# A change to a kernel

A Trainium2 kernel in Tile. Each change is traced through the code before it is run; then its result is given, and at the end why.

## The inputs

From the reference program:

~~~python
D_MODEL = 2048
BATCH = 1
SEQ = 256
DEPTH = 2
D_MIX = D_MODEL
EPS = 1e-6
SWA_HEAD_DIM = 64
SWA_HEADS = D_MIX // 2 // SWA_HEAD_DIM
SWA_KV_HEADS = 4
SWA_GROUP = SWA_HEADS // SWA_KV_HEADS
SWA_WIDTH = SWA_HEADS * SWA_HEAD_DIM
SWA_KV_WIDTH = SWA_KV_HEADS * SWA_HEAD_DIM
WINDOW = 128
ROT_DIM = SWA_HEAD_DIM // 4
ROPE_THETA = 500000.0
SG_WIDTH = D_MIX // 4
SG_GROUPS = 8
SG_GROUP_DIM = SG_WIDTH // SG_GROUPS
SG_CHUNK = 128
GLA_HEADS = 4
GLA_WIDTH = D_MIX // 4
GLA_DV = GLA_WIDTH // GLA_HEADS
GLA_DK = GLA_DV // 2
GLA_KEY_WIDTH = GLA_HEADS * GLA_DK
GLA_GATE_RANK = 16
GLA_GATE_TAU = 16.0
GLA_CHUNK = 64
IN_SIZES = (SWA_WIDTH, SWA_KV_WIDTH, SWA_KV_WIDTH,
            SG_WIDTH, SG_WIDTH,
            GLA_KEY_WIDTH, GLA_KEY_WIDTH, GLA_WIDTH,
            GLA_GATE_RANK,
            D_MIX)
IN_PROJ_WIDTH = SWA_WIDTH + 2 * SWA_KV_WIDTH + 2 * SG_WIDTH + 2 * GLA_KEY_WIDTH + GLA_WIDTH + GLA_GATE_RANK + D_MIX
CHUNK = 64
Q_BLOCK = 128
HA = 8
HB = 4
def setup_inputs(seed=0):
    out = dict(first_inputs(seed))
    for name, value in second_inputs(seed + 1).items():
        if name != "x":
            out[name + "_2"] = value
    return out
def setup_inputs(seed=0):
    import zlib
    import numpy as np
    out = dict(_drawn_inputs(seed))
    spreads = {}
    factors = {'swa_sinks': 7.861,
     'sg_ln_g': 6.328,
     'sg_ln_b': 8.0,
     'gla_b_gate': 3.141,
     'gla_norm_g': 2.973,
     'attn_norm_2': 3.655,
     'q_a_norm_2': 8.0,
     'kv_a_norm_2': 8.0,
     'lambda_q1_2': 7.929,
     'lambda_q2_2': 3.064,
     'lambda_k2_2': 3.648,
     'diff_subln_2': 5.616,
     'rel_bias_2': 7.268,
     'final_norm_2': 2.797}
    for name, (base, spread) in spreads.items():
        noise = np.random.default_rng([zlib.crc32(name.encode()), seed]).standard_normal(out[name].shape)
        drawn = base * np.exp(spread * noise) if base else spread * noise
        out[name] = __import__('jax').numpy.asarray(drawn.astype(out[name].dtype))
    for name, factor in factors.items():
        out[name] = (out[name] * factor).astype(out[name].dtype)
    return out
~~~

## The kernel

This version passes the check below. Parts that the changes do not touch are left out, as marked.

~~~python
import itertools
import math
from contextlib import ExitStack
import numpy as np
import concourse.bass as bass
import concourse.tile as tile
from concourse import mybir
from concourse._compat import with_exitstack
F32 = mybir.dt.float32
F32R = mybir.dt.float32r
I32 = mybir.dt.int32
U32 = mybir.dt.uint32
AF = mybir.ActivationFunctionType
ALU = mybir.AluOpType
AX = mybir.AxisListType
PSUM = bass.MemoryType.PSUM
ADD, SUB, MUL, MAX, MIN = ALU.add, ALU.subtract, ALU.mult, ALU.max, ALU.min
P = 128
S = 256
D = 2048
KT = D // P
DEPTH = 2
N1 = DEPTH
N2 = DEPTH
EPS = 1e-6
NEG = -1e30
DFF = 4 * D
C_ID, C_REV, C_ONE = 0, 128, 256
C_INV = 384
C_MISC = C_INV + 8
C_SWA = C_MISC + 8
C_CS = C_SWA + 256
C_LEV = C_CS + 128
C_CUM = C_LEV + 6 * 128
C_TAIL = C_CUM + 128
C_GM = C_TAIL + 128
C_MASK = C_GM + 7 * 128
C_MREV = C_MASK + 256
C_ALIBI = C_MREV + 256
C_END = C_ALIBI + 1024
# ... lines 41 to 87 left out
):
    nc = tc.nc
    V, A, PE, G = nc.vector, nc.scalar, nc.tensor, nc.gpsimd
    const = ctx.enter_context(tc.tile_pool(name="const", bufs=1))
    wp = ctx.enter_context(tc.tile_pool(name="wp", bufs=3))
    ring = ctx.enter_context(tc.tile_pool(name="ring", bufs=1))
    half = ctx.enter_context(tc.tile_pool(name="half", bufs=5))
    gacc = ctx.enter_context(tc.tile_pool(name="gacc", bufs=1))
    dr = ctx.enter_context(tc.tile_pool(name="dr", bufs=1, space=bass.MemoryType.DRAM))
    sm = ctx.enter_context(tc.tile_pool(name="sm", bufs=36))
    mm = ctx.enter_context(tc.tile_pool(name="mm", bufs=3, space=PSUM))
    aux = ctx.enter_context(tc.tile_pool(name="aux", bufs=4, space=PSUM))
    fin = ctx.enter_context(tc.tile_pool(name="fin", bufs=1, space=PSUM))
    uid = itertools.count()
    BUFS = {"act": 42, "pr": 6, "s": 4, "pT": 3, "y": 4, "k": 6}
    def tm(tag, shape=(P, 512), dt=F32):
        return ring.tile(list(shape), dt, tag=tag, bufs=BUFS[tag], name=f"{tag}{next(uid)}")
    def act_tile():
        return tm("act", (P, 2, S), F32R)
    def small(n=16):
        return sm.tile([P, 16], F32, tag="s", name=f"s{next(uid)}")[:, :n]
    def half_tile():
        return half.tile([P, S], F32, tag="h", name=f"h{next(uid)}")
    def gate_load(t, on):
        V.tensor_copy(out=t[0:1, 0:1], in_=on)
    def bank(pool=None, shape=(P, 512)):
        pool = pool or aux
        return pool.tile(list(shape), F32, tag="b", name=f"b{next(uid)}")
    C_RES = C_SWA
    cs = const.tile([P, C_RES], F32, name="cs")
    nc.sync.dma_start(out=cs, in_=cst[:, :C_RES])
    ident = cs[:, C_ID:C_ID + P]
# ... lines 120 to 122 left out
    junk = const.tile([P, 512], mybir.dt.bfloat16, name="junk")
    X = [[None] * 4 for _ in range(2)]
    def x_load(src, on=None):
        for n in range(4):
            for t in range(2):
                X[t][n] = tm("act")
                if on is not None:
                    gate_load(X[t][n], on)
                nc.sync.dma_start(out=X[t][n], in_=src[t * P:(t + 1) * P, n * 512:(n + 1) * 512])
    fm = const.tile([P, 3 * P], F32, name="fm")
# ... lines 133 to 146 left out
        V.tensor_copy(out=fm[:, g * P:g * P + n], in_=pb[:, :n])
    def both(name, ap):
        return [(name, l) for l in range(DEPTH)], ap.rearrange("l (r p) -> (l r) p", p=P)
    fm_load(0, [(["c"], c.rearrange("l (r p) -> (l r) p", p=P))])
    def fill_fm(on):
        fm_load(1, [both("bmod", b_mod), both("gpre", g_pre)], on)
        fm_load(2, [both("gpost", g_post), both("an", attn_norm_2), both("mn", mlp_norm_2), both("qn", q_a_norm_2),
                    both("kvn", kv_a_norm_2)], on)
    def fv(name, k0=0, n=1):
        o = fmap[name] + k0
        return fm[:, o:o + n]
    sc = const.tile([P, KT], F32, name="sc")
    A.activation(out=sc, in_=fv("c", 0, KT), func=AF.Silu)
    sink_bc = const.tile([P, DEPTH, 16], F32, name="sink_bc")
    def gain_row(ap):
        o = const.tile([P, P], F32, tag="gain", name=f"gain{next(uid)}")
        nc.sync.dma_start(out=o, in_=ap.partition_broadcast(P))
        return o
    sgb = const.tile([P, DEPTH, 8], F32, name="sgb")
    def fill_vectors():
        nc.gpsimd.dma_start(out=sink_bc, in_=swa_sinks.partition_broadcast(P))
        for l in range(DEPTH):
            st = tm("y")
            nc.gpsimd.dma_start(out=st[:8, :P], in_=sg_b[l])
            pb = bank()
            PE.transpose(pb[:, :8], st[:8, :P], ident[:8, :8])
            V.tensor_copy(out=sgb[:, l, :], in_=pb[:, :8])
    lam_init = [0.8 - 0.6 * math.exp(-0.3 * l) for l in range(DEPTH)]
    neglam = const.tile([P, DEPTH], F32, name="neglam")
# ... lines 176 to 183 left out
        V.tensor_reduce(out=ls.rearrange("p (i l) -> p i l", i=2), in_=lp, axis=AX.X, op=ADD)
        le = small(4)
        A.activation(out=le, in_=ls, func=AF.Exp)
        V.tensor_tensor(out=neglam, in0=le[:, 2:4], in1=le[:, 0:2], op=SUB)
# ... lines 188 to 190 left out
    def copy(eng, out, in_):
        if eng is A:
            A.copy(out=out, in_=in_)
        else:
            V.tensor_copy(out=out, in_=in_)
    def rstd(ss, n, width):
        a = small(width)
        V.tensor_scalar(out=a, in0=ss, scalar1=1.0 / n, scalar2=EPS, op0=MUL, op1=ADD)
        r = small(width)
        G.tensor_tensor(out=r, in0=a, in1=neghalf.to_broadcast([P, width]), op=ALU.pow)
        return r
    def put(dst, ps, scale=None):
        hi, lo = dst[:, 0, :], dst[:, 1, :]
        if scale is None:
            A.copy(out=hi, in_=ps)
            V.tensor_tensor(out=lo, in0=ps, in1=hi.bitcast(F32), op=SUB)
        else:
            A.activation(out=hi, in_=ps, func=AF.Copy, scale=scale)
            V.scalar_tensor_tensor(out=lo, in0=ps, scalar=scale, in1=hi.bitcast(F32), op0=MUL, op1=SUB)
    def put_sb(dst, full):
        hi, lo = dst[:, 0, :], dst[:, 1, :]
        A.copy(out=hi, in_=full)
        V.tensor_tensor(out=lo, in0=full, in1=hi.bitcast(F32), op=SUB)
    def raw_tile(tag="raw"):
        return wp.tile([P, 1024], F32, tag=tag, bufs={"raw": 5, "rawm": 2}[tag], name=f"{tag}{next(uid)}")
    def split(src, n):
        hi = wp.tile([P, 1024], F32R, tag="hi", name=f"hi{next(uid)}")
        lo = wp.tile([P, 1024], F32R, tag="lo", name=f"lo{next(uid)}")
        A.copy(out=hi[:, :n], in_=src)
        V.tensor_tensor(out=lo[:, :n], in0=src, in1=hi[:, :n].bitcast(F32), op=SUB)
        return hi, lo
    def w_unit(w, k0, n0, n, whole=()):
        for k in range(k0, k0 + 4, 2):
# ... lines 224 to 234 left out
            yield (k, parts)
    def three(ps, xa, xb, wh, wl, first, last):
        PE.matmul(ps, lhsT=xa, rhs=wh, start=first, stop=False)
        PE.matmul(ps, lhsT=xa, rhs=wl, start=False, stop=False)
        PE.matmul(ps, lhsT=xb, rhs=wh, start=False, stop=last)
    late = []
    def settle():
        while late:
            late.pop()()
    bg = {"work": iter(()), "rate": 0.0, "due": 0.0}
    def background(gens, rate):
        bg.update(work=itertools.chain(*gens), rate=rate, due=0.0)
    def pump():
        settle()
        bg["due"] += bg["rate"]
        while bg["due"] >= 1.0:
            bg["due"] -= 1.0
            next(bg["work"], None)
    def drain():
        for _ in bg["work"]:
            pass
        settle()
# ... lines 257 to 272 left out
    def gemm(w, xT, units, chunks, evict, after_unit=None):
        for ci, (n0, n) in enumerate(chunks):
            ps = gemm_chunk(w, xT, units, n0, n, after_unit)
            for t in range(2):
                evict(ci, t, ps[t])
    def softmax(ps, nh, nk, bias, scale, sink=None, rd=None):
        w = nk if sink is None else nk + 1
        s = tm("s", (P, 516))[:, :nh * w].rearrange("p (h k) -> p h k", h=nh)
# ... lines 281 to 285 left out
        V.tensor_reduce(out=nm, in_=s, axis=AX.X, op=MAX, negate=True)
# ... lines 287 to 292 left out
        V.reciprocal(out=rd, in_=den)
        return s[:, :, :nk], rd
    def turn(srcs, eng, m=None, tag="k"):
        pb = bank()
        for j, a in enumerate(srcs):
            if m is None:
                PE.transpose(pb[:, j * P:(j + 1) * P], a, ident)
            else:
                PE.matmul(pb[:, j * P:(j + 1) * P], lhsT=a, rhs=m, start=True, stop=True)
        o = tm(tag)
        copy(eng, o[:, :len(srcs) * P], pb[:, :len(srcs) * P])
        return o
    def y_turn(dst, ytm):
        for jj in range(0, 4, 2):
            pb = bank(shape=(P, 2, S))
            for j in range(2):
                for t in range(2):
                    PE.transpose(pb[:, j, t * P:(t + 1) * P], ytm[t][:, (jj + j) * P:(jj + j + 1) * P], ident)
            for j in range(2):
                put(dst[jj + j], pb[:, j, :])
    ssx = {}
    def x_done(t, n):
        if n == 0:
            ssx[t] = small(4)
        j = junk
        A.activation(out=j, in_=X[t][n], func=AF.Square, accum_out=ssx[t][:, n:n + 1])
    def x_rstd(t):
        a = small(1)
        V.tensor_reduce(out=a, in_=ssx[t], axis=AX.X, op=ADD)
        return rstd(a, D, 1)
    rope = const.tile([P, 2, 2, 16], F32, name="rope")
    def pieces(v):
        o, rest = [], v
        for _ in range(2):
            e = math.floor(math.log2(rest))
            q = math.floor(rest / 2.0 ** (e - 11)) * 2.0 ** (e - 11)
            o.append(q)
            rest -= q
        return o + [float(np.float32(rest))]
    magic = 1.5 * 2.0 ** 23
    def nearest(src, period):
        k = small(16)
        V.tensor_scalar(out=k, in0=src, scalar1=1.0 / period, scalar2=magic, op0=MUL, op1=ADD)
        V.tensor_scalar(out=k, in0=k, scalar1=-magic, scalar2=None, op0=ADD)
        return k
    def take(src, k, piece):
        V.scalar_tensor_tensor(out=src, in0=k, scalar=-piece, in1=src, op0=MUL, op1=ADD)
# ... lines 340 to 343 left out
        V.tensor_copy(out=pf, in_=pi_)
# ... lines 345 to 347 left out
        V.tensor_copy(out=ps2, in_=pb[:, :2])
# ... lines 349 to 365 left out
        V.tensor_scalar(out=ang, in0=ang, scalar1=lim, scalar2=-lim, op0=MIN, op1=MAX)
        sn = small(16)
        A.activation(out=sn, in_=ang, func=AF.Sin)
        ab = small(16)
        V.scalar_tensor_tensor(out=ab, in0=ang, scalar=-1.0, in1=ang, op0=MUL, op1=MAX)
        V.tensor_scalar(out=ab, in0=ab, scalar1=-1.0, scalar2=math.pi / 2, op0=MUL, op1=ADD)
        cn = small(16)
        A.activation(out=cn, in_=ab, func=AF.Sin)
# ... lines 374 to 378 left out
    def rotate(buf, nh, cos2, sin2, hf):
        m1 = half_tile() if nh * 2 * hf <= S else tm("s")
        m2 = half_tile() if nh * 2 * hf <= S else tm("y")
        a = m1[:, :nh * 2 * hf].rearrange("p (h d) -> p h d", h=nh)
        b = m2[:, :nh * 2 * hf].rearrange("p (h d) -> p h d", h=nh)
        V.tensor_tensor(out=a, in0=buf, in1=cos2.unsqueeze(1).to_broadcast([P, nh, 2 * hf]), op=MUL)
        V.tensor_tensor(out=b[:, :, :hf], in0=buf[:, :, hf:],
                        in1=sin2[:, :hf].unsqueeze(1).to_broadcast([P, nh, hf]), op=MUL)
        V.tensor_tensor(out=b[:, :, hf:], in0=buf[:, :, :hf],
                        in1=sin2[:, hf:].unsqueeze(1).to_broadcast([P, nh, hf]), op=MUL)
        V.tensor_tensor(out=buf, in0=a, in1=b, op=ADD)
    mod = {}
    def gemv(l, part, k0, nk, eng, tag, into=None):
        if (l, part) not in mod:
            mod[l, part] = const.tile([P, KT], F32, name=f"mod{l}_{part}")
# ... lines 394 to 396 left out
        acc = gacc.tile([P, 1024], F32, tag="gacc", name=f"gacc{next(uid)}")[:, :n]
        for u in range(0, KT, per):
            raw = raw_tile(tag)
            nc.sync.dma_start(
                out=raw.rearrange("p (k n) -> p k n", k=per),
                in_=w_mod[l, u * P:(u + per) * P, n0:n0 + n].rearrange("(k p) n -> p k n", p=P))
            for k in range(per):
                w = raw[:, k * n:(k + 1) * n]
                if u + k == 0:
                    eng.tensor_scalar(out=acc, in0=w, scalar1=sc[:, 0:1], scalar2=None, op0=MUL)
                else:
                    eng.scalar_tensor_tensor(out=acc, in0=w, scalar=sc[:, u + k:u + k + 1], in1=acc, op0=MUL, op1=ADD)
            if u + per == KT:
                def finish():
                    pb = bank(fin) if into is None else into
                    for i in range(nk):
                        PE.matmul(pb[:, i:i + 1], lhsT=acc[:, i * P:(i + 1) * P], rhs=ones[:, 0:1],
                                  start=True, stop=True)
                    if into is None:
                        mod_done(l, part, k0, nk, pb)
                late.append(finish)
            yield
        settle()
    def mod_done(l, part, k0, nk, pb):
        o = mod[l, part][:, k0:k0 + nk]
        V.tensor_tensor(out=o, in0=pb[:, :nk], in1=fv(("bmod", l), part * KT + k0, nk), op=ADD)
        if part == 1:
            V.scalar_tensor_tensor(out=o, in0=o, scalar=1.0, in1=fv(("gpre", l), k0, nk), op0=ADD, op1=MUL)
        elif part == 2:
            V.tensor_tensor(out=o, in0=o, in1=fv(("gpost", l), k0, nk), op=MUL)
    def gemv_pe(l, part, k0, nk, tag, pb):
        for i in range(nk):
            n0 = part * D + (k0 + i) * P
            for u in range(0, KT, 8):
                raw = raw_tile(tag)
                nc.sync.dma_start(
                    out=raw.rearrange("p (k n) -> p k n", k=8),
                    in_=w_mod[l, u * P:(u + 8) * P, n0:n0 + P].rearrange("(k p) n -> p k n", p=P))
                for k in range(8):
                    PE.matmul(pb[:, i:i + 1], lhsT=raw[:, k * P:(k + 1) * P], rhs=sc[:, u + k:u + k + 1],
                              start=(u + k == 0), stop=(u + k == KT - 1))
                yield
    def swa(l, q, kv, zs, yT):
        kb = bank(shape=(P, 2, S))
        for j in range(2):
            for t in range(2):
                PE.transpose(kb[:, j, t * P:(t + 1) * P], kv[t][:, j * P:(j + 1) * P], ident)
        kT = tm("k", (P, 2, S))
        copy(A, kT, kb)
        for cc in range(2):
            ys = []
            for t in range(2):
# ... lines 449 to 477 left out
                V.tensor_tensor(out=y, in0=y, in1=zs[t][cc], op=MUL)
                ys.append(y)
            y_turn([yT[4 * cc + j] for j in range(4)], ys)
    def gla(l, qk, vg, cg, zs, yT):
        gc = []
        for o, n in ((C_LEV, 512), (C_LEV + 512, 512), (C_GM, 512), (C_GM + 512, 384)):
            k = tm("pr")
            gate_load(k, qk[1][0:1, 0:1])
            nc.sync.dma_start(out=k[:, :n], in_=cst[:, o:o + n])
            gc.append(k)
        gate_up = half.tile([17, S], F32, tag="h", name=f"gate_up{l}")
        nc.sync.dma_start(out=gate_up[0:16, :], in_=gla_w_gate_up[l])
        nc.sync.dma_start(out=gate_up[16:17, :], in_=gla_b_gate[l:l + 1, :])
        gng = gain_row(gla_norm_g[l])
        qT, kT = tm("k"), tm("k")
        for i, (o, dst) in enumerate(((0, qT), (256, kT))):
            pb = bank()
            for t in range(2):
                for hp in range(2):
                    PE.transpose(pb[:, (2 * t + hp) * P:(2 * t + hp + 1) * P],
                                 qk[t][:, o + hp * P:o + (hp + 1) * P], ident)
            A.activation(out=dst, in_=pb, func=AF.Copy, scale=1.0 if i else 0.125)
        la = tm("k", (P, 2, S))
        for t in range(2):
            pb = bank()
            PE.transpose(pb[:16, :P], cg[t], ident)
            ct = half_tile()
            V.memset(ct[:17, :P], 1.0)
# ... lines 506 to 510 left out
            V.tensor_tensor(out=e[:, :256], in0=lb[:, :256], in1=e[:, 256:], op=MIN)
            A.activation(out=e[:, :256], in_=e[:, :256], func=AF.Exp)
            A.activation(out=e[:, :256], in_=e[:, :256], func=AF.Ln, bias=1.0)
            V.scalar_tensor_tensor(out=la[:, t, :], in0=lb[:, :256], scalar=0.0, in1=e[:, :256], op0=MIN, op1=SUB)
        blocks = [slice(i * P, (i + 1) * P) for i in range(4)]
        def decay(lv):
            eb = bank()
            for t in range(2):
                for hp in range(2):
                    PE.matmul(eb[:, blocks[2 * t + hp]], lhsT=la[:, t, hp * P:(hp + 1) * P],
                              rhs=gc[lv // 4][:, (lv % 4) * P:(lv % 4 + 1) * P], start=True, stop=True)
            e = tm("s", (P, 516))[:, :512]
            A.activation(out=e, in_=eb, func=AF.Exp)
            return e
        acc = [tm("k"), tm("k")]
        decays = {0: decay(0)}
        for lv in (6, 0, 1, 2, 3, 4, 5):
            if lv == 6:
                qe, ke = qT, kT
            else:
                ke = decays.pop(lv)
                qe = tm("pT")
# ... lines 533 to 541 left out
            for g in range(2):
                a3, s3 = (v.rearrange("p (h t) -> p h t", h=4) for v in (acc[g], sbs[g]))
                if lv == 6:
                    V.tensor_tensor(out=a3, in0=s3, in1=mk.to_broadcast([P, 4, P]), op=MUL)
                else:
                    V.copy_predicated(out=a3, mask=mk.bitcast(U32).to_broadcast([P, 4, P]), data=s3)
        eb = decays.pop(6)
        qb = tm("pT")
        V.tensor_tensor(out=qb, in0=eb, in1=qT, op=MUL)
# ... lines 551 to 553 left out
        kd = tm("s", (P, 516))[:, :512].rearrange("p (t d) -> p t d", t=2)
        A.activation(out=kd, in_=tb, func=AF.Exp)
        for t in range(2):
            V.tensor_tensor(out=kd[:, t, :], in0=kd[:, t, :], in1=qk[t][:, 256:512], op=MUL)
        states = [None]
        for c_ in range(3):
            t, ci = divmod(c_, 2)
            r = slice(ci * 64, (ci + 1) * 64)
            new = half.tile([P, 2, P], F32, tag="st", bufs=3, name=f"st{next(uid)}")
            ub = bank(shape=(P, 2, S))
# ... lines 564 to 566 left out
            for hp in range(2):
                for g in range(2):
                    d = slice(g * 64, (g + 1) * 64)
                    if c_ == 0:
                        V.tensor_copy(out=new[d, hp, :], in_=ub[d, hp, g * P:(g + 1) * P])
                    else:
                        last = (2 * t + hp) * P + ci * 64 + 63
                        V.scalar_tensor_tensor(out=new[d, hp, :], in0=states[-1][d, hp, :], scalar=eb[d, last:last + 1],
                                               in1=ub[d, hp, g * P:(g + 1) * P], op0=MUL, op1=ADD)
            states.append(new)
        obs = [bank(), bank()]
        for t in range(2):
            for hp in range(2):
                bl = blocks[2 * t + hp]
                for g in range(2):
                    d = slice(g * 64, (g + 1) * 64)
                    v = vg[t][:, (2 * hp + g) * P:(2 * hp + g + 1) * P]
                    for ci in range(2):
                        if states[2 * t + ci] is not None:
                            o = (2 * t + hp) * P + ci * 64
                            PE.matmul(obs[g][ci * 64:(ci + 1) * 64, bl], lhsT=qb[d, o:o + 64],
                                      rhs=states[2 * t + ci][d, hp, :], start=True, stop=False)
                    if t == 0:
                        o = hp * P
                        PE.matmul(obs[g][0:64, bl], lhsT=acc[g][:, o:o + 64], rhs=v, start=True, stop=True)
                        PE.matmul(obs[g][64:128, bl], lhsT=acc[g][:, o + 64:o + 128], rhs=v, start=False, stop=True)
                    else:
                        PE.matmul(obs[g][:, bl], lhsT=acc[g][:, bl], rhs=v, start=False, stop=True)
        ys = [head_norm([obs[h % 2][:, blocks[2 * t + h // 2]] for h in range(4)], gng, zs[t][3]) for t in range(2)]
        y_turn([yT[12 + j] for j in range(4)], ys)
    def head_norm(hs, gain, z=None):
        j = junk
        ss = small(4)
        for h in range(4):
            A.activation(out=j[:, h * P:(h + 1) * P], in_=hs[h], func=AF.Square, accum_out=ss[:, h:h + 1])
        r = rstd(ss, P, 4)
        y = tm("y")
# ... lines 604 to 609 left out
    def sgate(l, u, v, wT, zs, yT):
        lg, lb = tm("k"), tm("k")
        for a in (lg, lb):
            gate_load(a, v[1][0:1, 0:1])
        nc.sync.dma_start(out=lg, in_=sg_ln_g[l].partition_broadcast(P))
        nc.sync.dma_start(out=lb, in_=sg_ln_b[l].partition_broadcast(P))
        ys = []
        for t in range(2):
# ... lines 618 to 633 left out
            V.tensor_tensor(out=y, in0=y, in1=u[t], op=MUL)
            ys.append(y)
        y_turn([yT[8 + j] for j in range(4)], ys)
    CH1 = {"q0": (0, 512), "q1": (512, 512), "kv": (1024, 512), "su": (1536, 512), "sv": (2048, 512),
           "qk": (2560, 512), "v0": (3072, 264), "v1": (3336, 264)}
    CH1.update({f"z{j}": (3600 + 512 * j, 512) for j in range(4)})
    def make_hT(l, n, rb, hT, whole):
        for jj in range(0, 4, 2):
            pb = bank(aux if jj else mm, shape=(P, 2, S))
            for j in range(2):
                for t in range(2):
                    PE.transpose(pb[:, j, t * P:(t + 1) * P], X[t][n][:, (jj + j) * P:(jj + j + 1) * P], ident)
            for j in range(2):
                kt = 4 * n + jj + j
                f = half_tile()
                V.scalar_tensor_tensor(out=f, in0=pb[:, j, :], scalar=mod[l, 1][:, kt:kt + 1], in1=rb, op0=MUL, op1=MUL)
                sh = mod[l, 0][:, kt:kt + 1]
                if kt in whole:
                    hT[kt] = tm("act")[:, :S]
                    A.activation(out=hT[kt], in_=f, func=AF.Identity, bias=sh)
                    continue
                hT[kt] = act_tile()
                hi, lo = hT[kt][:, 0, :], hT[kt][:, 1, :]
                A.activation(out=hi, in_=f, func=AF.Identity, bias=sh)
                V.scalar_tensor_tensor(out=lo, in0=f, scalar=sh, in1=hi.bitcast(F32), op0=ADD, op1=SUB)
    def block1(l, phases, split_k, order, prepare, need_gate, whole=()):
        r = [x_rstd(t) for t in range(2)]
        pb = bank()
        for t in range(2):
            dg = half_tile()
            V.tensor_scalar(out=dg[:, :P], in0=ident, scalar1=r[t], scalar2=None, op0=MUL)
            PE.matmul(pb[:, t * P:(t + 1) * P], lhsT=ones, rhs=dg[:, :P], start=True, stop=True)
        rb = const.tile([P, S], F32, tag="rb", name=f"rb{l}")
        V.tensor_copy(out=rb, in_=pb[:, :S])
        hT, yT, val = {}, {}, {}
        def ytiles(k0, n):
            for k in range(k0, k0 + n):
                yT[k] = act_tile()
        def home(name, t):
            if (name, t) not in val:
                val[name, t] = small(16) if name == "cg" else tm("pr" if name == "kv" else "act")
            return val[name, t]
        def places(name, t, ps):
            if name == "v0":
                return [("v", home("v", t)[:, :264], ps)]
            if name == "v1":
                return [("v", home("v", t)[:, 264:], ps[:, :248]), ("cg", home("cg", t), ps[:, 248:])]
            return [(name, home(name, t), ps)]
        def finish(name, t, src):
            if name in ("q0", "q1"):
                o = val[name, t] = tm("pr")
                for g in range(2):
                    A.copy(out=o.rearrange("p (r g d) -> p g r d", r=4, g=2)[:, g],
                           in_=src.rearrange("p (g r d) -> p g r d", r=4, g=2)[:, g])
                rotate(o.rearrange("p (h d) -> p h d", h=8)[:, :, :16], 8, rope[:, t, 0, :], rope[:, t, 1, :], 8)
                return
            for nm, o, a in places(name, t, src):
                if src is val.get((name, t)):
                    a = o
                if name[0] == "z":
                    A.activation(out=o, in_=a, func=AF.Silu)
                elif name[0] == "s":
                    A.activation(out=o, in_=a, func=AF.Gelu_apprx_tanh)
                elif a is not o:
                    A.copy(out=o, in_=a)
                if name == "kv":
                    rotate(o[:, :256].rearrange("p (h d) -> p h d", h=4)[:, :, :16], 4,
                           rope[:, t, 0, :], rope[:, t, 1, :], 8)
        def project(name, units, first, last):
            ps = gemm_chunk(w_in[l], hT, units, *CH1[name], pump, whole)
            for t in range(2):
                if first and last:
                    finish(name, t, ps[t])
                    continue
                for nm, o, a in places(name, t, ps[t]):
                    if first:
                        A.copy(out=o, in_=a)
                    else:
                        V.tensor_tensor(out=o, in0=a, in1=o, op=ADD)
                if last and name[0] != "v":
                    finish(name, t, val[name, t])
        wT = []
        def get(name):
            return [val[name, t] for t in range(2)]
        def mix(name):
            zs = [[val.get((f"z{j}", t)) for j in range(4)] for t in range(2)]
            if name == "SWA":
                ytiles(0, 8)
                swa(l, [get("q0"), get("q1")], get("kv"), zs, yT)
            elif name == "GLA":
                ytiles(12, 4)
                gla(l, get("qk"), get("v"), get("cg"), zs, yT)
            else:
                for i in range(2):
                    wr = tm("s", (P, 4, P))
                    gate_load(wr[:, 0, :], val["z1", 1][0:1, 0:1])
                    nc.sync.dma_start(out=wr, in_=sg_w[l, 4 * i:4 * i + 4].rearrange("g t s -> t g s"))
                    G.affine_select(out=wr, in_=wr, pattern=[[0, 4], [-1, P]], compare_op=ALU.is_ge, fill=0.0,
                                    base=0, channel_multiplier=1)
                    wT.append(turn([wr[:, j, :] for j in range(4)], A))
                ytiles(8, 4)
                sgate(l, get("su"), get("sv"), wT, zs, yT)
        for p, units in enumerate(phases):
            prepare(p)
            for k0 in units:
                make_hT(l, k0 // 4, rb, hT, whole)
            end = p == len(phases) - 1
            for name in order:
                if name in CH1:
                    if split_k is None or name in split_k:
                        project(name, units, p == 0, end)
                    elif end:
                        project(name, sum(phases, ()), True, True)
                elif end:
                    mix(name)
        ggb = []
        def gate_rows():
            gg = mod[l, 2]
            for n in range(4):
                ggb.append(tm("act"))
                pb = bank()
                for j in range(4):
                    dg = half_tile()
                    V.tensor_scalar(out=dg[:, :P], in0=ident, scalar1=gg[:, 4 * n + j:4 * n + j + 1], scalar2=None,
                                    op0=MUL)
                    PE.matmul(pb[:, j * P:(j + 1) * P], lhsT=ones, rhs=dg[:, :P], start=True, stop=True)
                A.copy(out=ggb[n], in_=pb)
        outs = [[None] * 4 for _ in range(2)]
        sso = [small(4) for _ in range(2)]
        def ev_half(ci, t, ps):
            o = tm("act")
            outs[t][ci] = o
            A.copy(out=o, in_=ps)
        def ev_o(ci, t, ps):
            o = outs[t][ci]
            V.tensor_tensor(out=o, in0=ps, in1=o, op=ADD)
            A.activation(out=junk, in_=o, func=AF.Square, accum_out=sso[t][:, ci:ci + 1])
            V.tensor_tensor(out=o, in0=o, in1=ggb[ci], op=MUL)
        chunks = [(512 * j, 512) for j in range(4)]
        gemm(w_out[l], yT, (0, 4, 8), chunks, ev_half, pump)
        x_load(x[0] if l == 0 else spill, val["v", 1][0:1, 0:1])
        need_gate()
        gate_rows()
        gemm(w_out[l], yT, (12,), chunks, ev_o, pump)
        drain()
        ro = []
        for t in range(2):
            a = small(1)
            V.tensor_reduce(out=a, in_=sso[t], axis=AX.X, op=ADD)
            ro.append(rstd(a, D, 1))
        for n in range(4):
            for t in range(2):
                V.scalar_tensor_tensor(out=X[t][n], in0=outs[t][n], scalar=ro[t], in1=X[t][n], op0=MUL, op1=ADD)
                x_done(t, n)
                if l + 1 < N1:
                    nc.sync.dma_start(out=spill[t * P:(t + 1) * P, n * 512:(n + 1) * 512], in_=X[t][n])
    def x_turn(n, gname, dst):
        for jj in range(0, 4, 2):
            pb = bank(shape=(P, 2, S))
            for j in range(2):
                kt = 4 * n + jj + j
                for t in range(2):
                    PE.transpose(pb[:, j, t * P:(t + 1) * P], X[t][n][:, (jj + j) * P:(jj + j + 1) * P], ident)
            for j in range(2):
                kt = 4 * n + jj + j
                dst[kt] = act_tile()
                put(dst[kt], pb[:, j, :], scale=fv(gname, kt))
    def attend(nheads, score, bias, scale, vals, dst, m=None):
        for h0 in range(0, nheads, 4):
            pts = {}
            for t, hs in ((0, range(h0, h0 + 4)), (1, range(h0, h0 + 2)), (1, range(h0 + 2, h0 + 4))):
                nk = P * (t + 1)
                nh = len(hs)
                sb = bank()
                for i, h in enumerate(hs):
                    score(t, h, sb[:, i * nk:(i + 1) * nk], nk)
                e, rd = softmax(sb[:, :nh * nk].rearrange("p (h k) -> p h k", h=nh), nh, nk, bias(t, hs[0], nh), scale)
                V.tensor_tensor(out=e, in0=e, in1=rd.unsqueeze(2).to_broadcast([P, nh, nk]), op=MUL)
                pT = turn([e[:, i, b * P:(b + 1) * P] for i in range(nh) for b in range(t + 1)], A, m, tag="pT")
                for i, h in enumerate(hs):
                    for b in range(t + 1):
                        o = (i * (t + 1) + b) * P
                        pts[t, h, b] = pT[:, o:o + P]
            for h in range(h0, h0 + 4, 2):
                ob = bank(shape=(P, 2, S))
                for i in range(2):
                    for t in range(2):
                        for b in range(t + 1):
                            PE.matmul(ob[:, i, t * P:(t + 1) * P], lhsT=vals(b, h + i), rhs=pts[t, h + i, b],
                                      start=(b == 0), stop=(b == t))
                for i in range(2):
                    dst[h + i] = act_tile()
                    put(dst[h + i], ob[:, i, :])
    def block2(l, xT, r):
        units = (0, 4, 8, 12)
        mix = {}
        p0 = [[None, None], [None, None]]
        def ev_p0(ci, t, ps):
            o = tm("k")
            p0[t][ci] = o
            A.activation(out=o[:, :288], in_=ps, func=AF.Copy, scale=r[t])
        gemm(w_in_2[l], xT, units, [(0, 288), (288, 288)], ev_p0)
        pr = [[None] * 3 for _ in range(2)]
        def ev_p(ci, t, ps):
            pr[t][ci] = tm("pr")
            A.activation(out=pr[t][ci], in_=ps, func=AF.Copy, scale=r[t])
        gemm(w_in_2[l], xT, units, [(576, 512)], ev_p)
        rope2 = [small2(t) for t in range(2)]
        kr2 = []
        cqn, ckn = [], []
        for t in range(2):
            a, b = p0[t]
            j = junk
            ss = small(3)
            A.activation(out=j[:, :288], in_=a[:, :288], func=AF.Square, accum_out=ss[:, 0:1])
            A.activation(out=j[:, :96], in_=b[:, :96], func=AF.Square, accum_out=ss[:, 1:2])
            A.activation(out=j[:, :P], in_=b[:, 96:224], func=AF.Square, accum_out=ss[:, 2:3])
            V.tensor_tensor(out=ss[:, 0:1], in0=ss[:, 0:1], in1=ss[:, 1:2], op=ADD)
            rq = rstd(ss[:, 0:1], 384, 1)
            rk = rstd(ss[:, 2:3], 128, 1)
            n = tm("y")
            V.tensor_scalar(out=n[:, :288], in0=a[:, :288], scalar1=rq, scalar2=None, op0=MUL)
            V.tensor_scalar(out=n[:, 288:384], in0=b[:, :96], scalar1=rq, scalar2=None, op0=MUL)
            V.tensor_scalar(out=n[:, 384:512], in0=b[:, 96:224], scalar1=rk, scalar2=None, op0=MUL)
            cqn.append(n)
            rotate(b[:, 224:288].unsqueeze(1), 1, rope2[t][:, :64], rope2[t][:, 64:], 32)
            k2 = half_tile()
            for i in range(2):
                V.tensor_copy(out=k2[:, i * 64:(i + 1) * 64], in_=b[:, 224:288])
            kr2.append(k2)
        cT = [act_tile() for _ in range(4)]
        for jj in range(0, 4, 2):
            pb = bank(shape=(P, 2, S))
            for j in range(2):
                for t in range(2):
                    PE.transpose(pb[:, j, t * P:(t + 1) * P], cqn[t][:, (jj + j) * P:(jj + j + 1) * P], ident)
            for j in range(2):
                k = jj + j
                put(cT[k], pb[:, j, :], scale=fv(("qn", l), k) if k < 3 else fv(("kvn", l)))
        krT = turn([kr2[t][:, :P] for t in range(2)], A)
        krz = tm("k", (P, 2, S))
        V.memset(krz, 0.0)
        for g in range(2):
            V.tensor_copy(out=krz[g * 64:(g + 1) * 64, g, :], in_=krT[g * 64:(g + 1) * 64, :S])
        qn, qr = {}, [tm("pr"), tm("pr")]
        for hf in range(2):
            parts = []
            for k in range(3):
                raw = raw_tile()
                nc.sync.dma_start(out=raw[:, :768], in_=w_uq_2[l, k * P:(k + 1) * P, hf * 768:(hf + 1) * 768])
                parts.append(split(raw[:, :768], 768))
            for h2 in range(2):
                pb = bank(shape=(P, 2, S))
# ... lines 887 to 905 left out
        for hf in range(2):
            raw = raw_tile()
            nc.sync.dma_start(out=raw, in_=w_ukv_2[l, :, hf * 1024:(hf + 1) * 1024])
            hi, lo = split(raw, 1024)
            for h2 in range(2):
# ... lines 911 to 927 left out
        for t in range(2):
            rotate(qr[t].rearrange("p (h d) -> p h d", h=8), 8, rope2[t][:, :64], rope2[t][:, 64:], 32)
            qrT.append(turn([qr[t][:, j * P:(j + 1) * P] for j in range(4)], A))
        def score_a(t, h, o, nk):
            PE.matmul(o, lhsT=qn[h][:, t * P:(t + 1) * P], rhs=kn[h][:, :nk], start=True, stop=False)
            PE.matmul(o, lhsT=qrT[t][:, (h // 2) * P:(h // 2 + 1) * P], rhs=krz[:, h % 2, :nk],
                      start=False, stop=True)
        def bias_a(t, h, nh):
            nk = P * (t + 1)
            return [(slice(0, nh), msk[:, S - nk:S].unsqueeze(1).to_broadcast([P, nh, nk]))]
        attend(8, score_a, bias_a, 192 ** -0.5, lambda b, h: vv[b][h // 4][:, (h % 4) * P:(h % 4 + 1) * P], mix)
        for j in range(1, 3):
            gemm(w_in_2[l], xT, units, [(576 + 512 * j, 512)], lambda ci, t, ps: ev_p(j, t, ps))
        qT = [turn([pr[t][0][:, h * P:(h + 1) * P] for h in range(4)], A) for t in range(2)]
        kT = [turn([pr[t][1][:, h * P:(h + 1) * P] for h in range(4)], A) for t in range(2)]
        vb = [pr[t][2] for t in range(2)]
        ali = [tm("act", (P, 2, S)) for _ in range(2)]
        for i in range(2):
            gate_load(ali[i][:, 0, :], vb[1][0:1, 0:1])
            nc.sync.dma_start(out=ali[i], in_=cst[:, C_ALIBI + 512 * i:C_ALIBI + 512 * (i + 1)].rearrange(
                "p (a b) -> p a b", a=2))
        sub = gain_row(diff_subln_2[l])
        V.tensor_scalar(out=sub, in0=sub, scalar1=1.0 - lam_init[l], scalar2=None, op0=MUL)
        ys = []
        for t in range(2):
# ... lines 953 to 955 left out
            for h0 in range(0, 4, per):
# ... lines 957 to 966 left out
                for n in range(2):
                    bias = [(slice(i, i + 2), ali[(h0 + i) // 2][:, :, S - nk:]) for i in range(0, per, 2)]
                    ev.append(softmax(sbs[n][:, :per * nk].rearrange("p (h k) -> p h k", h=per), per, nk, bias, 0.125))
                (e0, r0), (e1, r1) = ev
                V.tensor_scalar(out=r1, in0=r1, scalar1=neglam[:, l:l + 1], scalar2=None, op0=MUL)
# ... lines 972 to 976 left out
                for i in range(per):
                    for b in range(t + 1):
                        o = (i * (t + 1) + b) * P
                        PE.matmul(ob[:, (h0 + i) * P:(h0 + i + 1) * P], lhsT=pT[:, o:o + P],
                                  rhs=vb[b][:, (h0 + i) * P:(h0 + i + 1) * P], start=(b == 0), stop=(b == t))
            ys.append(head_norm([ob[:, h * P:(h + 1) * P] for h in range(4)], sub))
        for j in range(4):
            mix[8 + j] = act_tile()
        y_turn([mix[8 + j] for j in range(4)], ys)
        pr = [[None] * 3 for _ in range(2)]
        gemm(w_in_2[l], xT, units, [(2112 + 512 * j, 512) for j in range(3)], ev_p)
        qT = [turn([pr[t][0][:, h * P:(h + 1) * P] for h in range(4)], A, rev) for t in range(2)]
        kT = [turn([pr[t][1][:, h * P:(h + 1) * P] for h in range(4)], A) for t in range(2)]
        vc = [pr[t][2] for t in range(2)]
        rb = [tm("act") for _ in range(3)]
        srcs = [(0, 0, 4, 0), (1, 0, 2, 1), (1, 2, 2, 2)]
        for t, h0, nh, i in srcs:
            nk = P * (t + 1)
            gate_load(rb[i], vc[1][0:1, 0:1])
            v = rb[i].rearrange("p (h k) -> p h k", h=nh)
            nc.sync.dma_start(out=v, in_=bass.AP(rel_rev_2.tensor, (l * 4 + h0) * 384 + 129 - P * t,
                                                 [[1, P], [384, nh], [1, nk]]))
            V.tensor_tensor(out=v, in0=v, in1=msk[:, 512 - nk:512].unsqueeze(1).to_broadcast([P, nh, nk]), op=ADD)
        def score_c(t, h, o, nk):
            for b in range(t + 1):
                PE.matmul(o[:, b * P:(b + 1) * P], lhsT=qT[t][:, h * P:(h + 1) * P], rhs=kT[b][:, h * P:(h + 1) * P],
                          start=True, stop=True)
        def bias_c(t, h, nh):
            i = 0 if t == 0 else 1 + h // 2
            return [(slice(0, nh), rb[i].rearrange("p (h k) -> p h k", h=nh))]
        mc = {}
# ... lines 1008 to 1010 left out
        mT = {}
        def ev_o(ci, t, ps):
            xc = X[t][ci]
            V.tensor_tensor(out=xc, in0=ps, in1=xc, op=ADD)
            x_done(t, ci)
            if t == 1:
                x_turn(ci, ("mn", l), mT)
        gemm(w_o_2[l], mix, units, [(512 * j, 512) for j in range(4)], ev_o)
        r2 = []
        for t in range(2):
            a = x_rstd(t)
            b = small(1)
            V.tensor_tensor(out=b, in0=a, in1=a, op=MUL)
            r2.append(b)
        hT = {}
        nT = {}
        def up(qd):
            for g in range(2):
                ps = [bank(aux if g % 2 else mm if f < 3 else fin) for f in range(4)]
                for u in range(4):
                    for kk, pairs in w_unit(w_up_2[l], 4 * u, qd * 1024 + g * 512, 512):
                        for f in range(4):
                            for j, (wh, wl) in enumerate(pairs):
                                a = mT[kk + j]
                                PE.matmul(ps[f], lhsT=wh[:, f * P:(f + 1) * P], rhs=a.rearrange("p a b -> p (a b)"),
                                          start=(kk + j == 0), stop=False)
                                PE.matmul(ps[f][:, S:], lhsT=wl[:, f * P:(f + 1) * P], rhs=a[:, 0, :],
                                          start=False, stop=(kk + j == KT - 1))
                for f in range(4):
                    b = half_tile()
                    A.copy(out=b, in_=ps[f][:, S:])
                    s = half_tile()
                    V.tensor_tensor(out=s, in0=ps[f][:, :S], in1=b, op=ADD)
                    s2 = half_tile()
                    V.scalar_tensor_tensor(out=s2, in0=s, scalar=0.0, in1=s, op0=MAX, op1=MUL)
                    k = qd * 8 + g * 4 + f
                    hT[k] = act_tile()
                    put_sb(hT[k], s2)
        def down(qd):
            def ev(ci, t, ps):
                xc = X[t][ci]
                V.scalar_tensor_tensor(out=xc, in0=ps, scalar=r2[t], in1=xc, op0=MUL, op1=ADD)
                if qd == 7:
                    x_done(t, ci)
                    if t == 1 and l + 1 < N2:
                        x_turn(ci, ("an", l + 1), nT)
            gemm(w_down_2[l], hT, tuple(range(qd * 8, qd * 8 + 8, 4)), [(512 * j, 512) for j in range(4)], ev)
        up(0)
        for qd in range(1, 8):
            up(qd)
            down(qd - 1)
        down(7)
        return nT
    def small2(t):
        o = rope2_t[t]
        return o
    rope2_c = const.tile([P, 2, 128], F32, name="rope2")
    rope2_t = [rope2_c[:, t, :] for t in range(2)]
    def fill_rope2():
        rp = tm("y")
        nc.gpsimd.dma_start(out=rp[:, :128], in_=cst[:, C_CS:C_CS + 128])
        for t in range(2):
            co, si = rp[:, 64 * t:64 * t + 32], rp[:, 64 * t + 32:64 * t + 64]
            V.tensor_copy(out=rope2_t[t][:, 0:32], in_=co)
            V.tensor_copy(out=rope2_t[t][:, 32:64], in_=co)
            V.tensor_scalar(out=rope2_t[t][:, 64:96], in0=si, scalar1=-1.0, scalar2=None, op0=MUL)
            V.tensor_copy(out=rope2_t[t][:, 96:128], in_=si)
    spill = dr.tile([S, D], F32, name="spill")
    def mods(l, part, *ranges, eng=V, tag="rawm"):
        return [gemv(l, part, k0, nk, eng, tag) for k0, nk in ranges]
    def run(gens):
        for g in gens:
            for _ in g:
                pass
    ORDER = ["q0", "q1", "kv", "z0", "z1", "SWA", "su", "sv", "z2", "SG", "qk", "v0", "v1", "z3", "GLA"]
    def prepare0(p):
        drain()
        if p == 0:
            background(mods(0, 1, (4, 4)) + mods(0, 0, (4, 4)), 16 / UN0)
        elif p == 1:
            fill_rope()
            fill_vectors()
            background(mods(0, 1, (8, 4)) + mods(0, 0, (8, 4)), 16 / UN0)
        elif p == 2:
            background(mods(0, 1, (12, 4)) + mods(0, 0, (12, 4)), 16 / UN0)
        else:
            background(mods(0, 2, (0, 8), (8, 8)) + mods(1, 1, (0, 8)) + mods(1, 0, (0, 8)), 64 / RATE0)
    def prepare1(p):
        drain()
        if p == 0:
            background(mods(1, 1, (8, 8)) + mods(1, 0, (8, 8)), 32 / UN1)
        else:
            background(mods(1, 2, (0, 8), (8, 8)), 32 / RATE1)
    UN0 = 9
    UN1 = 24
    RATE1 = 44
    NPE = 2
# ... lines 1108 to 1110 left out
    pb = bank()
    scale, shift = mods(0, 1, (0, 4), tag="raw")[0], gemv_pe(0, 0, 0, NPE, "raw", pb)
    for i in range(4):
        next(scale)
        next(shift, None)
    fill_fm(None)
    run([scale])
    x_load(x[0])
    for n in range(4):
        for t in range(2):
            x_done(t, n)
    run([gemv(0, 0, NPE, 4 - NPE, V, "raw", pb[:, NPE:])])
    mod_done(0, 0, 0, 4, pb)
    mask1 = const.tile([P, 512], F32, tag="mask", name="mask1")[:, :S]
    nc.gpsimd.dma_start(out=mask1, in_=cst[:, C_SWA:C_SWA + S])
    if N1:
        block1(0, [(0,), (4,), (8,), (12,)], SPLIT0, ORDER, prepare0, lambda: None, WHOLE0)
    if N1 > 1:
        block1(1, [(0, 4), (8, 12)], None, ["z0", "z1", "z2", "z3"] + [n for n in ORDER if n[0] != "z"],
               prepare1, drain)
    if N2:
        fill_lambda()
        fill_rope2()
        msk = const.tile([P, 512], F32, tag="mask", name="msk")
        nc.sync.dma_start(out=msk, in_=cst[:, C_MASK:C_MASK + 512])
        xT = {}
        for n in range(4):
            x_turn(n, ("an", 0), xT)
        for l in range(N2):
            r = [x_rstd(t) for t in range(2)]
            xT = block2(l, xT, r)
        r = [x_rstd(t) for t in range(2)]
        for n in range(4):
            fb = tm("y")
            nc.sync.dma_start(out=fb, in_=final_norm_2[n * 512:(n + 1) * 512].partition_broadcast(P))
            for t in range(2):
                o = tm("s")
                V.scalar_tensor_tensor(out=o, in0=X[t][n], scalar=r[t], in1=fb, op0=MUL, op1=MUL)
                nc.sync.dma_start(out=out[0, t * P:(t + 1) * P, n * 512:(n + 1) * 512], in_=o)
    else:
        for t in range(2):
            for n in range(4):
                nc.sync.dma_start(out=out[0, t * P:(t + 1) * P, n * 512:(n + 1) * 512], in_=X[t][n])
_INS = ['x', 'c', 'positions', 'w_mod', 'b_mod', 'g_pre', 'g_post', 'w_in', 'w_out', 'swa_sinks', 'sg_w', 'sg_b',
        'sg_ln_g', 'sg_ln_b', 'gla_w_gate_up', 'gla_b_gate', 'gla_norm_g', 'attn_norm_2', 'w_in_2', 'q_a_norm_2',
        'kv_a_norm_2', 'w_uq_2', 'w_ukv_2', 'lambda_q1_2', 'lambda_k1_2', 'lambda_q2_2', 'lambda_k2_2',
        'diff_subln_2', 'rel_bias_2', 'w_o_2', 'mlp_norm_2', 'w_up_2', 'w_down_2', 'final_norm_2']
_OUTS = [((1, S, D), 'float32')]
def _layout(name, a):
    if name == 'rel_bias_2':
        a = np.concatenate([a[..., ::-1], np.repeat(a[..., :1], 64, axis=-1)], axis=-1)
    return np.ascontiguousarray(a)
def kernel(**inputs):
    import concourse.bacc as _bacc
    from concourse.bass_utils import run_bass_kernel_spmd as _run
    nc = _bacc.Bacc("TRN2", target_bir_lowering=False, num_devices=1)
    arrays, args = {}, []
    named = [(n, _layout(n, np.asarray(inputs[n]))) for n in _INS] + [('cst', _constants())]
    for name, a in named:
        arrays[f"in_{name}_dram"] = a
        args.append(nc.dram_tensor(f"in_{name}_dram", a.shape, mybir.dt.from_np(a.dtype), kind="ExternalInput").ap())
    for i, (shape, dtype) in enumerate(_OUTS):
        dt = mybir.dt.from_np(np.dtype(dtype))
        args.append(nc.dram_tensor(f"out_{i}_dram", shape, dt, kind="ExternalOutput").ap())
    with tile.TileContext(nc) as tc:
        kernel_body(tc, *args)
    r = _run(nc, [arrays], core_ids=[0])
    return r.results[0]["out_0_dram"]
~~~

## The check

Each version is built for the chip and then run in the instruction-level simulator with its race detector on. The run must end, and the outputs must be finite and agree with the reference within bounds. A version can fail by a data race, a semaphore race, a deadlock, NaN or inf, wrong values, a read of memory that it has not written, or a refusal by the build. The simulator fills memory that was never written with NaN and refuses most reads of bytes that still belong to an earlier tile. Tile gives a tile its slot at its first write; tiles of one tag take their slots in the order in which the code first writes them, while other ready work may be reordered; a deadlock over slots is found when the kernel is built.

## Change 1, to the kernel above

~~~diff
--- before.py
+++ after.py
@@ -661,7 +661,7 @@
         pb = bank()
         for t in range(2):
             dg = half_tile()
-            V.tensor_scalar(out=dg[:, :P], in0=ident, scalar1=r[t], scalar2=None, op0=MUL)
+            A.activation(out=dg[:, :P], in_=ident, func=AF.Copy, scale=r[t])
             PE.matmul(pb[:, t * P:(t + 1) * P], lhsT=ones, rhs=dg[:, :P], start=True, stop=True)
         rb = const.tile([P, S], F32, tag="rb", name=f"rb{l}")
         V.tensor_copy(out=rb, in_=pb[:, :S])
@@ -754,8 +754,7 @@
                 pb = bank()
                 for j in range(4):
                     dg = half_tile()
-                    V.tensor_scalar(out=dg[:, :P], in0=ident, scalar1=gg[:, 4 * n + j:4 * n + j + 1], scalar2=None,
-                                    op0=MUL)
+                    A.activation(out=dg[:, :P], in_=ident, func=AF.Copy, scale=gg[:, 4 * n + j:4 * n + j + 1])
                     PE.matmul(pb[:, j * P:(j + 1) * P], lhsT=ones, rhs=dg[:, :P], start=True, stop=True)
                 A.copy(out=ggb[n], in_=pb)
         outs = [[None] * 4 for _ in range(2)]
@@ -824,6 +823,7 @@
                 for i in range(2):
                     dst[h + i] = act_tile()
                     put(dst[h + i], ob[:, i, :])
+    gains, last = [], [[], []]
     def block2(l, xT, r):
         units = (0, 4, 8, 12)
         mix = {}
@@ -1052,9 +1052,17 @@
                 V.scalar_tensor_tensor(out=xc, in0=ps, scalar=r2[t], in1=xc, op0=MUL, op1=ADD)
                 if qd == 7:
                     x_done(t, ci)
-                    if t == 1 and l + 1 < N2:
+                    if l + 1 == N2:
+                        last[t].append(tm("s"  if t else "pr", (P, 516) if t else (P, 512))[:, :512])
+                        V.tensor_tensor(out=last[t][ci], in0=xc, in1=gains[ci], op=MUL)
+                    elif t == 1:
                         x_turn(ci, ("an", l + 1), nT)
             gemm(w_down_2[l], hT, tuple(range(qd * 8, qd * 8 + 8, 4)), [(512 * j, 512) for j in range(4)], ev)
+        if l + 1 == N2:
+            for n in range(4):
+                gains.append(tm("y"))
+                gate_load(gains[n], r2[1][0:1, :])
+                nc.sync.dma_start(out=gains[n], in_=final_norm_2[n * 512:(n + 1) * 512].partition_broadcast(P))
         up(0)
         for qd in range(1, 8):
             up(qd)
@@ -1140,12 +1148,13 @@
             r = [x_rstd(t) for t in range(2)]
             xT = block2(l, xT, r)
         r = [x_rstd(t) for t in range(2)]
-        for n in range(4):
-            fb = tm("y")
-            nc.sync.dma_start(out=fb, in_=final_norm_2[n * 512:(n + 1) * 512].partition_broadcast(P))
-            for t in range(2):
-                o = tm("s")
-                V.scalar_tensor_tensor(out=o, in0=X[t][n], scalar=r[t], in1=fb, op0=MUL, op1=MUL)
+        for t in range(2):
+            for n in range(4):
+                o = last[t][n]
+                if n % 2:
+                    A.activation(out=o, in_=o, func=AF.Copy, scale=r[t])
+                else:
+                    V.tensor_scalar(out=o, in0=o, scalar1=r[t], scalar2=None, op0=MUL)
                 nc.sync.dma_start(out=out[0, t * P:(t + 1) * P, n * 512:(n + 1) * 512], in_=o)
     else:
         for t in range(2):
~~~

### Trace

1. The diff, hunk by hunk.
 - `block1` start: the diagonal `dg` (tag "h", 5 slots) is written by ScalarE instead of VectorE, with `scale=r[t]`.
 - `gate_rows`: the same move for four `dg` per `n`, with scale `gg[:, 4*n+j:...]`.
 - New lists `gains, last = [], [[], []]` in the kernel body, before `block2`.
 - `down(7)` of the last layer: adds `last[t]` tiles (tag "pr", 6 slots, for t=0; tag "s", 4 slots, for t=1) holding `xc * gains[ci]`. The `x_turn` branch becomes `elif t == 1`.
 - Before `up(0)` of the last layer: four "y" tiles (4 slots) are gated on `r2[1]` and loaded by DMA from `final_norm_2`.
 - Tail: `last[t][n]` is scaled in place by `r[t]`, odd n on ScalarE and even n on VectorE, then stored.

2. First hunk: is ScalarE `Copy` with a [P,1] scale legal here? `ident` is a slice of `cs`, fp32 in SBUF; `dg[:, :P]` is fp32 in SBUF; `r[t]` is a [P,1] slice from `rstd`. The Trainium skill states that ACTIVATE computes func(scale*in+bias), with scale allowed as a per-partition operand, so the diagonal holds 1*r and the rest 0*r=0. `ev_p` uses the same form, `func=AF.Copy, scale=r[t]`, on a PSUM input; the skill allows SBUF or PSUM. The values equal those of the multiply by VectorE.

3. Does the engine change alter ordering in the first hunk? The reader is `PE.matmul(... rhs=dg[:, :P])`, a tracked RAW dependence from ScalarE to TensorE. The writer waits for `r[t]`, made by `G.tensor_tensor` pow, which Tile also tracks. The two `dg` take two of five "h" slots in the same code order as before. Nothing earlier on ScalarE depends on `rb`, so there is no loop.

4. `gate_rows`: can ScalarE block itself? For n=0, ScalarE writes dg0..dg3 (four slots of five), then `A.copy(out=ggb[0], in_=pb)` waits for four matmuls. Those need only the four dg and `ones`. For n=1, dg4 may take the fifth slot, and dg5 needs dg0's slot, freed by a matmul that the preceding copy has already waited for. n=3 is the same. Each of these ScalarE waits points at TensorE work whose ScalarE inputs come earlier, so they form no cycle. `mod[l, 2]` is written by `mod_done` under the same calls as before, and its slice [P,1] has the right shape. `ggb[n]` is still first written by the same copy, so the order of "act" slots is unchanged.

5. Names: is `last` or `gains` shadowed? `three` and `project` have `last` as a parameter, and `gla` assigns `last = (2 * t + hp) * P ...`, which makes it local to `gla`. `ev` in `down` only reads the list from the body, and `append` is no rebinding. The printed body of `block2` assigns neither name. The module-level tail reads the same list. The lists are created before `block2` is called, so the closures find them.

6. Gains: who writes them before `ev` reads? At l=1, `l + 1 == N2` (2 == 2) holds, and four tiles are appended before `up(0)`. Per tile: `gate_load(gains[n], r2[1][0:1, :])` copies a [1,1] into `t[0:1, 0:1]`; `r2[1]` is `small(1)`, so `[0:1, :]` is [1,1]. Then the DMA overwrites all of [128,512], WAW-ordered behind the copy. `V.tensor_tensor(... in1=gains[ci])` reads the DMA's bytes, all of them written. At l=0 the block is skipped, and `ev` takes `elif t == 1`, which equals the old condition because l+1=1<2.

7. Are four "y" slots enough while `gains` lives until `down(7)`? Printed "y" takers: `cqn`, `rotate` with wide heads, `head_norm`, `fill_rope2`. All precede the gains block in code at l=1. `up` takes "h" and "act"; `down` takes nothing of "y"; `w_unit` is partly left out, but its visible helpers `raw_tile` and `split` use the wp pool. Earlier "y" tiles are read by `y_turn` and rotations that do not depend on gains. The old tail's `fb = tm("y")` is removed, so no fifth request follows. This fits exactly four of four.

8. Could the gated DMAs stall the sync queue in a circle? They wait for `r2[1]`, which needs the `w_o_2` product with all its weights loaded earlier in code. Weight loads for `up(0)` may sit behind them, but `r2` needs none of those. The chain runs one way.

9. `last` tiles, first trip: ci=0, t=0 appends `last[0][0]`, a "pr" tile; t=1 appends `last[1][0]`, an "s" tile (P,516) cut to 512. The index `last[t][ci]` equals the just-appended element because `gemm` runs `ci` outer and calls `evict` once per t. Middle trip ci=2: lengths become 3, index 2. Last trip ci=3: four "pr" of six, four "s" of four. Are there later takers of "s"? The old `o = tm("s")` is gone, and softmax's last use lies before `w_o_2`. Earlier "pr" tiles (qr, pr[t][*]) had their last readers in the attention parts, which wait for nothing here. All four "s" can therefore be held to the end.

10. Values: `xc` is updated by `V.scalar_tensor_tensor`, then squared by ScalarE in `x_done`, then read by the new multiply. Both reads follow the write; two readers of one SBUF tile do not conflict, and both inputs start at partition 0. The tail gives (x*g)*r where the old gave (x*r)*g, a rounding difference only.

11. Tail: `r` reads `ssx`, filled for n=0..3 in `down(7)`. In-place scaling on ScalarE or VectorE precedes the store by a tracked dependence. The `out` slices cover t=0,1 and n=0..3 once each. `small` has 36 slots; between `r2` and its last use only the few `ssx` tiles are taken in the printed lines.

12. Space: no tag is new, and the shapes do not exceed the (P,516) and (P,512) already used under their tags, so pool sizes stay.

13. Weighing: the riskiest new access is the four `gains` held in a four-slot tag across all of `up` and `down`. It closes because the old `fb = tm("y")` line was removed and no "y" request follows. No fault stands; the forecast is a pass, with the hidden lines of `w_unit` and `gemm_chunk` as the remaining doubt.

Verdict before the run: it passes the check (chance of passing: 90 in 100).

### Result

The version passed the check.

## Why change 1 passed

A near version was refused by the build:

~~~text
AssertionError: tensor_copy partition size mismatch: AP[0] has 1 partitions, AP[1] has 128 partitions
  line 1185, in kernel: kernel_body(tc, *args)
  line 1149, in kernel_body: xT = block2(l, xT, r)
  line 1064, in block2: gate_load(gains[n], r2[1])
  line 112, in gate_load: V.tensor_copy(out=t[0:1, 0:1], in_=on)
~~~

From that version to this one:

~~~diff
--- before.py
+++ after.py
@@ -1062,5 +1062,5 @@
             for n in range(4):
                 gains.append(tm("y"))
-                gate_load(gains[n], r2[1])
+                gate_load(gains[n], r2[1][0:1, :])
                 nc.sync.dma_start(out=gains[n], in_=final_norm_2[n * 512:(n + 1) * 512].partition_broadcast(P))
         up(0)
~~~

The place closest to breaking is the gate in front of the four gain loads. `gate_load` runs `V.tensor_copy(out=t[0:1, 0:1], in_=on)`, so its destination has one partition, and `on` has to have one too. `r2[1]` is `b = small(1)`, a [128,1] slice. Handed over whole, it gives the near version's message: "AP[0] has 1 partitions, AP[1] has 128 partitions", raised at `gate_load(gains[n], r2[1])`. The passing line hands over `r2[1][0:1, :]`, a [1,1] slice, and the two versions differ in that line alone. The deciding rule, equal partition counts in a `tensor_copy`, comes from the builder's message.

The rest holds by the printed code. The four `gains` fill the four "y" slots and stay live until `down(7)`; no printed line asks for a "y" tile after them, since the tail's `fb = tm("y")` is removed. The four "s" and four "pr" tiles of `last` fit 4 and 6 slots, as `o = tm("s")` is gone too. Each DMA overwrites the gated element with the whole [128,512] row block before `in1=gains[ci]` reads it.

On a chip. No chip run of this version is shown, and a pass in the simulator leaves that open.

The trace in hindsight. The forecast was right. Step 6 decided it: it formed the shape of `r2[1][0:1, :]` as [1,1] against `t[0:1, 0:1]`, the very point on which the near version was refused. Step 7 closed the slot count for "y", and step 9 for "s" and "pr".

Step 5 is false in part: "The module-level tail reads the same list" misplaces the tail, which stands inside `kernel_body`, as the message's frames show; the closure argument survives.

Step 7's list of printed "y" takers leaves out `st = tm("y")` in `fill_vectors`. That call runs in `prepare0`, long before the gains, so the count stands. Step 13 overstates the removal of `fb = tm("y")`: a request placed after the last reader in `down(7)` would only wait for a slot that is then freed. What matters is that no "y" request on which that reader depends, directly or not, comes between the gain loads and that reader.

Steps 7 and 13 rest partly on the left-out lines of `w_unit` and `gemm_chunk`; the pass settles, since a deadlock over slots is found when the kernel is built, that these ask for no slot that blocks.

To carry over. When a tile load is newly gated through a one-element copy, check that the gating operand is sliced to the destination's partition count, and that between tiles which fill all slots of a tag and their last readers there comes no request for the same tag on which those readers depend, directly or not.
